# A change to a kernel

A Trainium2 kernel in Tile for eight cores. Each change is traced through the code before it is run; then its result is given, and at the end why.

## The inputs

From the reference program:

~~~python
D_MODEL = 1024
BATCH = 1
SEQ = 2048
DEPTH = 1
CHUNK = 64
QBLOCK = 128
EPS = 1e-6
NEG_INF = -1e30
DA_HEADS = 4
DA_QK_DIM = 64
DA_V_DIM = 128
DA_WIDTH = DA_HEADS * DA_V_DIM
GDN_HEADS = 4
GDN_K_DIM = 128
GDN_V_DIM = 128
GDN_WIDTH = GDN_HEADS * GDN_V_DIM
CONV_K = 4
GDN_CONV_DIM = 2 * GDN_HEADS * GDN_K_DIM + GDN_HEADS * GDN_V_DIM
N_BRANCH = 2
N_GROUPS = 4
EXPERTS_PER_GROUP = 8
N_EXPERTS = N_GROUPS * EXPERTS_PER_GROUP
TOP_K = 2
D_EXPERT = 512
MOE_BLOCK = 128
IN_SPLITS = [DA_HEADS * 2 * DA_QK_DIM, DA_HEADS * 2 * DA_QK_DIM, DA_HEADS * DA_V_DIM,
             GDN_HEADS * GDN_K_DIM, GDN_HEADS * GDN_K_DIM, GDN_HEADS * GDN_V_DIM, GDN_HEADS * GDN_V_DIM,
             GDN_HEADS, GDN_HEADS, N_BRANCH * D_MODEL]
D_IN = sum(IN_SPLITS)
kernel_name = 'hybrid_diffattn_gdn_hmoe_adaln'
~~~

The reference program's inputs, by name, type and shape, before any split over the cores:

~~~text
x: bfloat16 [1, 2048, 1024]
c: bfloat16 [1, 1024]
w_ada: bfloat16 [1, 1024, 6144]
b_ada: bfloat16 [1, 6144]
norm1_gain: bfloat16 [1, 1024]
w_in: bfloat16 [1, 1024, 5640]
da_q_norm: bfloat16 [1, 64]
da_k_norm: bfloat16 [1, 64]
da_lambda_q1: bfloat16 [1, 64]
da_lambda_k1: bfloat16 [1, 64]
da_lambda_q2: bfloat16 [1, 64]
da_lambda_k2: bfloat16 [1, 64]
da_out_norm: bfloat16 [1, 128]
gdn_conv: bfloat16 [1, 4, 1536]
gdn_a_log: bfloat16 [1, 4]
gdn_dt_bias: bfloat16 [1, 4]
gdn_out_norm: bfloat16 [1, 128]
w_branch_a: bfloat16 [1, 512, 1024]
w_branch_b: bfloat16 [1, 512, 1024]
w_out: bfloat16 [1, 1024, 1024]
norm2_gain: bfloat16 [1, 1024]
w_group: bfloat16 [1, 1024, 4]
b_group: bfloat16 [1, 4]
w_router: bfloat16 [1, 1024, 32]
b_router: bfloat16 [1, 32]
w1: bfloat16 [1, 32, 1024, 512]
w3: bfloat16 [1, 32, 1024, 512]
w2: bfloat16 [1, 32, 512, 1024]
~~~

## The kernel

This version passes the check below. Parts that the changes do not touch are left out, as marked.

~~~python
import math
import numpy as np
import ml_dtypes
import concourse.bass as bass
from concourse import mybir
from concourse.kernels.custom_comms import mesh
from concourse.libnrt import PhysicalAddress, get_dma_mask_from_physical, logical_to_physical_core_id
F = mybir.dt.float32
H = mybir.dt.float16
FR = mybir.dt.float32r
B = mybir.dt.bfloat16
I32 = mybir.dt.int32
U32 = mybir.dt.uint32
ACT = mybir.ActivationFunctionType
OP = mybir.AluOpType
AX = mybir.AxisListType
G8 = [list(range(8))]
EPS = 1e-6
def input_shard_spec():
    c8 = ("core_a", "core_b", "hbm")
    return {"w_ada": (None, None, c8), "b_ada": (None, c8)}
def _consts():
# ... lines 23 to 64 left out
def kernel(tc, ins, outs):
    nc = tc.nc
    dbg = {o.name: o for o in outs[1:]}
    V, S, T, P = nc.vector, nc.scalar, nc.tensor, nc.gpsimd
    pid = nc.partition_id()
# ... lines 70 to 78 left out
    es = ExitStack()
    with es:
        pc = es.enter_context(tc.sbuf_pool(name="pc", bufs=1))
        ps = es.enter_context(tc.psum_pool(name="ps", bufs=1))
        def psum(shape, dt=F, tag="mm", name="pst"):
            return ps.tile(shape, dt, tag=tag, bufs={"mm": 3, "tp": 1, "at": 3, "wm": 1}[tag], name=name)
        def warm(n=1):
            for _ in range(n):
                T.matmul(wmt[:], identb, csb[:, 256:768], start=True, stop=True)
        rows = pc.tile([96, 128], B, name="rows")
# ... lines 89 to 92 left out
        es_m = ExitStack()
        pm = es_m.enter_context(tc.sbuf_pool(name="pmod", bufs=1, side="right"))
        csb = pc.tile([128, 1280], B, name="csb")
        nc.sync.dma_start(csb[:, 0:128], d_cb[:, 0:128])
        wada = pm.tile([128, 8, 768], B, name="wada")
# ... lines 98 to 100 left out
        xo = pc.tile([128, 2, 1024], B, name="xo")
        xh = pm.tile([8, 1024], B, name="xh")
        for t in range(2):
            nc.sync.dma_start(xo[:, t, :], x[bass.ds(pid * 128 + t * 1024, 128), :])
        nc.sync.dma_start(xh[0:4, :], x[bass.ds(((pid + 7) % 8) * 128 + 124, 4), :])
        nc.sync.dma_start(xh[4:8, :], x[bass.ds(pid * 128 + 1020, 4), :])
        misc = pc.tile([128, 8], F, name="misc")
        nc.sync.dma_start(misc[:], d_misc[bass.ds(pid, 1), :, :].rearrange("o p f -> p (o f)"))
        cst = pc.tile([128, 642], F, name="cst")
        nc.scalar.dma_start(rows[22:30, :], ins["norm2_gain"][0, :].rearrange("(k p) -> k p", p=128))
# ... lines 111 to 115 left out
        ident_ = pc.tile([128, 128], F, name="ident_")
# ... lines 117 to 119 left out
        identr = pc.tile([128, 128], FR, name="identr")
        V.tensor_copy(identr[:], identb)
        identh = pc.tile([128, 128], H, name="identh")
        V.tensor_copy(identh[:], identb)
        ones2r = pc.tile([128, 2], FR, name="ones2r")
        V.memset(ones2r[:].bitcast(F), 1.0)
        half2r = pc.tile([128, 2], FR, name="half2r")
# ... lines 127 to 129 left out
        negh = pc.tile([128, 1], F, name="negh")
        V.memset(negh[:], -0.5)
        def rsq(dst, src, eps):
            V.tensor_scalar(dst, src, eps, None, OP.add)
            P.tensor_tensor(dst, dst, negh[0:dst.shape[0], :].to_broadcast(list(dst.shape)), OP.pow)
        def rsq_v(pool, dst, src, eps, tag):
            shp = list(dst.shape)
            xx, tf, ti = (pool.tile(shp, d, tag=tag + n, bufs=2, name=tag + n) for d, n in ((F, "x"), (F, "f"), (I32, "i")))
            V.tensor_scalar(xx[:], src, eps, None, OP.add)
            V.tensor_single_scalar(ti[:], xx[:].bitcast(I32), 1, OP.arith_shift_right)
            V.tensor_copy(tf[:], ti[:])
# ... lines 141 to 143 left out
            for n in range(3):
                V.scalar_tensor_tensor(tf[:], y, -0.5, y, OP.mult, OP.mult)
                V.tensor_tensor(tf[:], tf[:], xx[:], OP.mult)
                V.scalar_tensor_tensor(dst if n == 2 else y, tf[:], 1.5, y, OP.add, OP.mult)
        cols = pc.tile([128, 96], F, name="cols")
        pcol = psum([128, 96], B, tag="tp")
# ... lines 150 to 158 left out
        modc = pc.tile([128, 48], F, name="modc")
        th = pm.tile([128, 8], F, name="th")
        S.activation(th[:], cols[:, 0:8], ACT.Tanh, scale=0.5)
        sc = pm.tile([128, 8], F, name="sc")
        V.scalar_tensor_tensor(sc[:], th[:], 1.0, cols[:, 0:8], OP.add, OP.mult)
        V.tensor_scalar(sc[:], sc[:], 0.5, None, OP.mult)
        s2 = pm.tile([128, 8, 2], B, name="s2")
# ... lines 166 to 171 left out
        m6 = pm.tile([128, 6], F, name="m6")
        m12 = pm.tile([128, 12], F, name="m12")
# ... lines 174 to 177 left out
        m8 = pc.tile([128, 8, 6], F, name="m8")
        mesh.tile_mesh_allgather_device(tc, m8[:], m6[:], "R P F -> S P R F", replica_groups=G8)
        V.tensor_copy(modc[:], m8[:].rearrange("p r j -> p (r j)"))
        dta = pc.tile([128, 2], B, name="dta")
        lt = pc.tile([128, 4, 64], B, name="lt")
        A1 = pc.tile([128, 8], F, name="A1")
        V.scalar_tensor_tensor(A1[:], modc[:, 8:16], 1.0, cols[:, 14:22], OP.add, OP.mult)
        V.tensor_scalar(A1[:], A1[:], 32.0, None, OP.mult)
        A2 = pc.tile([128, 8], F, name="A2")
        es_r = ExitStack()
        recv = es_r.enter_context(tc.sbuf_pool(name="recv", bufs=1))
        RA = recv.tile([128, 8, 512], FR, name="RA")
        RV = recv.tile([128, 8, 260], H, name="RV")
        RB = recv.tile([128, 8, 520], H, name="RB")
        RG = RB[:, :, 512:520].bitcast(F)
        zt = pc.tile([128, 2, 512], H, name="zt")
        gt = pc.tile([128, 2, 2048], H, name="gt")
        es_w = ExitStack()
        pw = es_w.enter_context(tc.sbuf_pool(name="pw", bufs=1))
        hT = pw.tile([128, 8, 2, 132], H, name="hT")
        def xnorm(dst, src, n):
            junk = pm.tile([128, 1024], F, tag="junk", bufs=1, name="junk")
            ss = pm.tile([128, 1], F, tag="ss", bufs=3, name="ss")
            S.activation(junk[0:n, :], src, ACT.Square, accum_out=ss[0:n, :])
            rsq(ss[0:n, :], ss[0:n, :], 1024 * EPS)
            S.activation(dst, src, ACT.Copy, scale=ss[0:n, 0:1])
        xn = pm.tile([128, 2, 1024], F, name="xn")
        xhn = pm.tile([8, 1024], F, name="xhn")
# ... lines 206 to 211 left out
        for k2 in range(4):
# ... lines 213 to 217 left out
            for dk in range(2):
                k = 2 * k2 + dk
                if dk:
                    V.tensor_scalar(hT[:, k, :, 4:132], pt[:, dk, :, :], A1[:, k:k + 1], modc[:, k:k + 1], OP.mult, OP.add)
                else:
                    S.activation(hT[:, k, :, 4:132], pt[:, dk, :, :], ACT.Identity, scale=A1[:, k:k + 1], bias=modc[:, k:k + 1])
        for k in range(8):
# ... lines 225 to 227 left out
        V.tensor_scalar(A2[:], A2[:], 32.0, None, OP.mult)
        es_m.close()
        es_o = ExitStack()
        pC = es_o.enter_context(tc.sbuf_pool(name="pC", bufs=1, side="right"))
        recvC = pC.tile([128, 8, 384], H, name="recvC")
        wa = pC.tile([128, 4, 1024], B, name="wa")
        wbb = pC.tile([128, 4, 1024], B, name="wbb")
        wo = pC.tile([128, 8, 1024], B, name="wo")
        es_s = ExitStack()
        psnd = es_s.enter_context(tc.sbuf_pool(name="psnd", bufs=1, side="right"))
        def load_cols(c0, n=512, hold=None):
            wf = pw.tile([128, 8, 512], B, tag="wf", bufs=5, name="wf")
            for hh in range(2):
                if hold is not None:
                    V.tensor_copy(wf[0:1, hh * 4, 0:2], hold)
                nc.sync.dma_start(wf[:, hh * 4:hh * 4 + 4, 0:n], w_in[hh * 512:(hh + 1) * 512, c0:c0 + n].rearrange("(k p) f -> p k f", p=128))
            return wf
        def tokmm(wf, n, t):
            pq = psum([128, 512], tag="mm")
            for k in range(8):
                T.matmul(pq[:, 0:n], hT[:, k, t, 4:132], wf[:, k, 0:n], start=(k == 0), stop=(k == 7))
            return pq
        def gates_z(c, wf):
            for t in range(2):
                pq = tokmm(wf, 512, t)
                tt = pw.tile([128, 512], F, tag="tz", bufs=2, name="tz")
                S.activation(tt[:], pq[:], ACT.Tanh, scale=0.5)
                if c == 4:
                    V.scalar_tensor_tensor(zt[:, t, :], tt[:], 1.0, pq[:], OP.add, OP.mult)
                else:
                    V.tensor_scalar(gt[:, t, c * 512:(c + 1) * 512], tt[:], 0.5, 0.5, OP.mult, OP.add)
        gcol = lambda c: 3072 if c == 4 else 3592 + c * 512
        sendB = psnd.tile([128, 8, 520], H, tag="send", name="sendB")
        sendG = sendB[:, :, 512:520].bitcast(F)
        gv = sendG.rearrange("p (h t) e -> p t h e", t=2)
        for sec in range(3):
            wf = load_cols(1536 + sec * 512, hold=m8[0:1, 7, 0:2] if sec else None)
            if sec == 0:
                V.tensor_copy(cst[0:1, 0:2], m8[0:1, 7, 0:2])
                V.tensor_copy(csb[0:1, 128:130], m8[0:1, 7, 0:2])
            wg = load_cols(gcol((4, 0, 1)[sec]), hold=m8[0:1, 7, 0:2] if sec == 0 else None)
            if sec == 0:
                nc.sync.dma_start(cst[:], d_cf[:, :])
# ... lines 271 to 273 left out
            for hd in range(4):
# ... lines 275 to 278 left out
                y = pw.tile([128, 2, 128], F, tag="y", bufs=3, name="y")
# ... lines 280 to 282 left out
                tt = pw.tile([128, 2, 128], F, tag="tt", bufs=3, name="tt")
                S.activation(tt[:], y[:], ACT.Tanh, scale=0.5)
                if sec < 2:
                    dst = sendB[:, 2 * hd:2 * hd + 2, sec * 128:sec * 128 + 128]
                    V.scalar_tensor_tensor(dst, tt[:], 1.0, y[:], OP.add, OP.mult)
                    sq = pw.tile([128, 2, 128], FR, tag="sq", bufs=2, name="sq")
                    P.tensor_tensor(sq[:], dst, dst, OP.mult)
                    for t in range(2):
                        T.matmul(psc[:, hd, t, :], sq[:, t, :], ones2r[:], start=True, stop=True)
                    src, c0 = [sendB[:, 2 * hd + t, 128:256] for t in range(2)], 256
                else:
                    sv = pw.tile([128, 2, 128], H, tag="sv", bufs=2, name="sv")
                    V.scalar_tensor_tensor(sv[:], tt[:], 1.0, y[:], OP.add, OP.mult)
                    src, c0 = [sv[:, t, :] for t in range(2)], 384
                if sec:
                    pt = psum([128, 2, 128], H, tag="at")
                    for t in range(2):
                        T.transpose(pt[:, t, :], src[t], identh[:])
                    S.mul(sendB[:, 2 * hd:2 * hd + 2, c0:c0 + 128], pt[:], 1.0 if sec == 1 else 0.5)
                if hd == 1:
                    gates_z((4, 0, 1)[sec], wg)
# ... lines 304 to 307 left out
        for t in range(2):
            pq = tokmm(wf, 8, t)
            V.tensor_copy(gv[:, t, :, 0:2], pq[:, 0:8].rearrange("p (e h) -> p h e", e=2))
        mesh.tile_mesh_alltoall_device(tc, RB[:].bitcast(F), sendB[:].bitcast(F), replica_groups=G8)
        sendV = psnd.tile([128, 8, 260], H, name="sendV")
        sv4 = sendV[:].rearrange("p s (t d) -> p s t d", d=130)
# ... lines 314 to 316 left out
        for t in range(2):
            pq = tokmm(wf, 512, t)
            src = pq[:].rearrange("p (h d) -> p h d", d=128)
            dst = sv4[:, :, t, 0:128].rearrange("p (h m) d -> p h m d", m=2)
            V.tensor_copy(dst[:, :, 0, :], src)
            S.copy(dst[:, :, 1, :], src)
        mesh.tile_mesh_alltoall_device(tc, RV[:], sendV[:], replica_groups=G8)
        sendQ = psnd.tile([64, 8, 512], FR, tag="send", name="sendQ")
        wqk = [load_cols(0), load_cols(512)]
        for g in range(2):
            raw4 = pw.tile([128, 4, 256], F, tag="si4", bufs=2, name="raw4")
            psc = psum([128, 4, 2, 2], tag="tp")
            for s in range(4):
# ... lines 330 to 336 left out
                sq = pw.tile([128, 256], FR, tag="sq", bufs=2, name="sq")
# ... lines 338 to 340 left out
            rq = pw.tile([128, 16], F, tag="rq", bufs=2, name="rq")
            rsq_v(pw, rq[:], psc[:].rearrange("p s t e -> p (s t e)"), 64 * EPS, "rn")
            rqr = pw.tile([128, 16, 64], FR, tag="rqr2", bufs=1, name="rqr2")
            S.copy(rqr[:], rq[:].unsqueeze(2).to_broadcast([128, 16, 64]))
            for s in range(4):
# ... lines 346 to 350 left out
                V.scalar_tensor_tensor(sendQ[:, g * 4 + s, 256:512], raw4[64:128, s, :], cols[64:128, 80:81], prf[64:128, :], OP.mult, OP.mult)
        mesh.tile_mesh_alltoall_device(tc, RA[0:64, :, :], sendQ[:], replica_groups=G8)
        V.memset(RA[64:128, :, :].bitcast(F), 0.0)
        V.memset(RA[96:97, :, 256:512].bitcast(F), 1.0)
        nc.sync.dma_start(dta[:, 0:1], ins["gdn_dt_bias"][0, bass.ds(pid // 2, 1)].partition_broadcast(128))
        nc.sync.dma_start(dta[:, 1:2], ins["gdn_a_log"][0, bass.ds(pid // 2, 1)].partition_broadcast(128))
        for n, nm in enumerate(("da_lambda_q1", "da_lambda_k1", "da_lambda_q2", "da_lambda_k2")):
            nc.sync.dma_start(lt[:, n, :], ins[nm][0, :].partition_broadcast(128))
        am = recv.tile([128, 256], B, name="am")
        nc.sync.dma_start(am[:], d_cm[bass.ds(pid, 1), :, :].rearrange("o p f -> p (o f)"))
        nc.sync.dma_start(RA[64:65, :, :].rearrange("p r f -> p (r f)").bitcast(F), d_sl[bass.ds(pid, 1), :, :].rearrange("o p f -> p (o f)"))
        for c in (2, 3):
            gates_z(c, load_cols(gcol(c)))
        es_w.close()
        hold = RA[0:1, 7, 510:512].bitcast(F)
        for wt_, nm_, kk in ((wa, "w_branch_a", 4), (wbb, "w_branch_b", 4), (wo, "w_out", 8)):
            S.copy(wt_[0:1, 0, 0:2], hold)
            nc.sync.dma_start(wt_[:], ins[nm_][0].rearrange("(k p) f -> p k f", p=128))
        d_y = [nc.dram_tensor("d_y%d" % c, [2048, 512], B) for c in range(2)]
        d_yr = [nc.dram_tensor("d_yr%d" % c, [2048, 512], B) for c in range(2)]
        zr = pc.tile([128, 512], B, name="zr")
# ... lines 372 to 376 left out
        nlam = pc.tile([128, 1], F, name="nlam")
        with tc.sbuf_pool(name="plam", bufs=1) as pl:
            pr = pl.tile([128, 2, 64], F, name="pr")
            V.tensor_tensor(pr[:], lt[:, 0::2, :], lt[:, 1::2, :], OP.mult)
            sm = pl.tile([128, 2], F, name="sm")
            V.tensor_reduce(sm[:], pr[:], AX.X, OP.add)
            ex = pl.tile([128, 2], F, name="ex")
# ... lines 384 to 394 left out
        g2b = pc.tile([128, 1024], F, name="g2b")
        g1b = pC.tile([128, 1024], F, name="g1b")
        wr = pC.tile([128, 8, 36], B, name="wr")
# ... lines 398 to 401 left out
        rb = pC.tile([128, 36], B, name="rb")
        nc.sync.dma_start(rb[:, 0:32], ins["b_router"][0, :].partition_broadcast(128))
        nc.sync.dma_start(rb[:, 32:36], ins["b_group"][0, :].partition_broadcast(128))
        wrf = pC.tile([128, 8, 36], F, name="wrf")
        rbf = pC.tile([128, 36], F, name="rbf")
        def prepare():
            for dst, c0 in ((g1b, 16), (g2b, 40)):
                for hh in range(2):
                    pb = psum([128, 512], tag="tp")
                    for k in range(4):
                        T.matmul(pb[:, k * 128:(k + 1) * 128], modc[:, c0 + hh * 4 + k:c0 + hh * 4 + k + 1].to_broadcast([128, 128]), ident, start=True, stop=True)
                    S.copy(dst[:, hh * 512:(hh + 1) * 512], pb[:])
            P.tensor_copy(wrf[:], wr[:])
            pb = psum([128, 36], tag="tp")
# ... lines 416 to 420 left out
        sendC = psnd.tile([128, 8, 384], H, tag="send", name="sendC")
        es_g = ExitStack()
        pg = es_g.enter_context(tc.sbuf_pool(name="pg", bufs=1, side="right"))
        tri, blk = cst[:, 128:256], cst[:, 256:384]
        hm = [cst[:, 640:641], cst[:, 641:642]]
        onesf = pg.tile([128, 128], F, name="onesf")
        V.memset(onesf[:], 1.0)
        dtf = pg.tile([128, 2], F, name="dtf")
# ... lines 429 to 431 left out
        zb = pg.tile([128, 2, 8], F, name="zb")
        V.tensor_scalar(zb[:, 0, :], RG[:, :, 1], dtf[:, 0:1], None, OP.add)
        V.tensor_scalar(zb[:, 1, :], RG[:, :, 0], -1.0, None, OP.mult)
        ab = pg.tile([128, 2, 8], F, name="ab")
        S.activation(ab[:], zb[:], ACT.Abs)
        ln4 = pg.tile([128, 4, 8], F, name="ln4")
# ... lines 438 to 441 left out
        sp = pg.tile([128, 2, 8], F, name="sp")
        V.scalar_tensor_tensor(sp[:], zb[:], 0.0, ln4[:, 0:2, :], OP.max, OP.add)
        ggc = pg.tile([128, 8], F, name="ggc")
        V.tensor_scalar(ggc[:], sp[:, 0, :], dtf[:, 1:2], None, OP.mult)
        lnq = pg.tile([128, 8], F, name="lnq")
        V.tensor_scalar(lnq[:], ln4[:, 2, :], -0.5, -0.5 * math.log(128.0), OP.mult, OP.add)
        lnk = pg.tile([128, 8], F, name="lnk")
        V.tensor_scalar(lnk[:], ln4[:, 3, :], -0.5, None, OP.mult)
        gh = pg.tile([128, 2, 8], F, name="gh")
# ... lines 451 to 456 left out
        gcl = pg.tile([128, 16], F, name="gcl")
        gc, gl = gcl[:, 0:8], gcl[:, 8:16]
        egl = pg.tile([128, 2, 8], F, name="egl")
        V.tensor_copy(gcl[:], p1[:, 0:16])
        S.activation(egl[:].rearrange("p a t -> p (a t)"), p1[:, 16:32], ACT.Exp)
        row2 = pg.tile([128, 2, 8], F, name="row2")
        V.tensor_tensor(row2[:, 0, :], gc, lnq[:], OP.add)
        gk = pg.tile([128, 8], F, name="gk")
        V.tensor_tensor(gk[:], lnk[:], sp[:, 1, :], OP.subtract)
        V.tensor_tensor(row2[:, 1, :], gc, gk[:], OP.add)
        hl = pg.tile([128, 2, 2, 8], H, name="hl")
        V.tensor_copy(hl[:, :, 0, :], row2[:])
        V.tensor_tensor(hl[:, :, 1, :], row2[:], hl[:, :, 0, :], OP.subtract)
        nbc = pg.tile([128, 8], F, name="nbc")
        V.tensor_tensor(nbc[:], lnk[:], gc, OP.subtract)
        ex3 = pg.tile([128, 3, 8], F, name="ex3")
# ... lines 473 to 476 left out
        QD = pg.tile([128, 8, 128], FR, name="QD")
        KV = pg.tile([128, 8, 256], H, name="KV")
        QK = pg.tile([128, 8, 128], H, name="QK")
        kd = pg.tile([128, 8, 128], H, name="kd")
        TT = pg.tile([128, 8, 128], H, name="TT")
        wmt = psum([128, 512], tag="wm")
        es_g2 = ExitStack()
        pg2 = es_g2.enter_context(tc.sbuf_pool(name="pg2", bufs=1, side="right"))
        LT = pg2.tile([128, 8, 128], H, name="LT")
        Tm = pg2.tile([128, 8, 128], H, name="Tm")
        P.tensor_copy(Tm[:], ident.unsqueeze(1).to_broadcast([128, 8, 128]))
        P.tensor_copy(TT[:], ident.unsqueeze(1).to_broadcast([128, 8, 128]))
        for q4 in range(2):
            sl4 = slice(q4 * 4, q4 * 4 + 4)
            def rowb(pb, n, more):
                for t in range(4):
                    for e in range(2):
                        T.matmul(pb[:, t, :], hl[:, n, e, q4 * 4 + t:q4 * 4 + t + 1].to_broadcast([128, 128]), identh[:], start=(e == 0), stop=(e == 1 and not more))
                    if more:
                        T.matmul(pb[:, t, :], identb, csb[:, 128:256], start=False, stop=True)
            dts = []
            for n in range(2):
                pb = psum([128, 4, 128], tag="mm")
                rowb(pb, n, True)
                DT = pg2.tile([128, 4, 128], F, tag="DT%d" % n, bufs=2, name="DT")
# ... lines 502 to 506 left out
            er = pg2.tile([128, 4, 128], F, tag="er", bufs=2, name="er")
# ... lines 508 to 516 left out
            P.tensor_tensor(QD[:, sl4, :], RB[:, sl4, 0:128], er[:], OP.mult)
        for n, (dst, c0) in enumerate(((kd[:], 256), (KV[:, :, 0:128], 256), (KV[:, :, 128:256], 384))):
            for q4 in range(2):
                sl4 = slice(q4 * 4, q4 * 4 + 4)
                P.tensor_tensor(dst[:, sl4, :], RB[:, sl4, c0:c0 + 128], ex3[:, n, sl4].unsqueeze(2).to_broadcast([128, 4, 128]), OP.mult)
        for n in range(6):
            for q4 in range(2):
                sl4 = slice(q4 * 4, q4 * 4 + 4)
                LM = pg2.tile([128, 4, 128], H, tag="LM", bufs=3, name="LM")
                V.tensor_tensor(LM[:], LT[:, sl4, :], csb[:, 256 + n * 128:384 + n * 128].unsqueeze(1).to_broadcast([128, 4, 128]), OP.mult)
# ... lines 527 to 529 left out
                X = pg2.tile([128, 4, 128], H, tag="X", bufs=2, name="X")
# ... lines 531 to 540 left out
                V.tensor_tensor(TT[:, sl4, :], TT[:, sl4, :], py[:], OP.subtract)
        es_g2.close()
        pg3 = es_g2.enter_context(tc.sbuf_pool(name="pg3", bufs=1, side="right"))
        uu = pg3.tile([128, 8, 128], H, name="uu")
        AT = pg3.tile([128, 16, 128], FR, name="AT")
        G = pg3.tile([128, 8, 128], FR, name="G")
        St = pg3.tile([128, 17, 256], FR, name="St")
        for t in range(8):
            pu = psum([128, 256], tag="mm")
            T.matmul(pu[:], TT[:, t, :], KV[:, t, :], start=True, stop=True)
            wf_ = pg3.tile([128, 128], H, tag="wf_", bufs=2, name="wf_")
# ... lines 552 to 558 left out
            for a in range(2):
                V.scalar_tensor_tensor(AT[:, 2 * t + a, :], ident, egl[:, a, t:t + 1], (pA1[:] if a else pA[:, 0, :]), OP.mult, OP.subtract)
            V.tensor_tensor(QD[:, t, :], QD[:, t, :].bitcast(F), pA[:, 2, :], OP.subtract)
        V.memset(St[:, 0, 0:128].bitcast(F), 0.0)
# ... lines 563 to 569 left out
        SE = pg3.tile([128, 8, 128], F, name="SE")
        mesh.tile_mesh_allgather_device(tc, SE[:], St[:, 16, 0:128].bitcast(F), "R P F -> S P R F", replica_groups=G8)
        for t in range(8):
            pG = psum([128, 128], tag="mm")
# ... lines 574 to 581 left out
        Sin = pg3.tile([128, 128], FR, name="Sin")
        V.tensor_scalar(Sin[:], SE[:, bass.ds((pid // 2) * 2, 1), :].rearrange("p o f -> p (o f)"), misc[:, 5:6], None, OP.mult)
        for t in range(8):
            pf_ = psum([128, 128], tag="tp")
# ... lines 586 to 590 left out
        with tc.sbuf_pool(name="pat", bufs=1) as pt_:
            mx = pt_.tile([128, 16, 4], F, name="mx")
            nm = pt_.tile([128, 16], F, name="nm")
            V.memset(mx[:], -3e38)
            def grp(n, off, c, m):
                t, r0 = c // 2, (c % 2) * 4
                return RA[0:n, r0:r0 + m, off + t * 128:off + t * 128 + 128]
            def scores_max(g):
                for i in range(4 * g, 4 * g + 4):
                    for c in range(g + 1):
                        m = 4 if c < g else i - 4 * g + 1
                        n = m * 128
                        pq = psum([128, 512], tag="at")
                        last = c == g
                        T.matmul(pq[:, 0:n].rearrange("p (m f) -> p m f", f=128), qs(128, i), grp(128, 256, c, m), start=True, stop=not last)
                        if last:
                            T.matmul(pq[:, n - 128:n], identb, am[:, 0:128], start=False, stop=True)
# ... lines 608 to 611 left out
                nr = pt_.tile([4, 128], FR, tag="nr", bufs=2, name="nr")
# ... lines 613 to 615 left out
            def attend(g):
                PT = []
                for kt in range(4 * g + 4):
                    d = max(0, kt - 4 * g)
                    pq = psum([128, 512], tag="at")
                    t, r0 = g // 2, (g % 2) * 4
                    T.matmul(pq[:, d * 128:512].rearrange("p (m f) -> p m f", f=128), ks(128, kt), RA[:, r0 + d:r0 + 4, t * 128:t * 128 + 128], start=True, stop=kt < 4 * g)
                    if kt >= 4 * g:
                        T.matmul(pq[:, d * 128:(d + 1) * 128], identb, am[:, 128:256], start=False, stop=True)
                    e = pt_.tile([128, 512], H, tag="PT%d" % (npt[0] % 24), bufs=1, name="PT")
# ... lines 626 to 628 left out
                for rr_ in range(4):
# ... lines 630 to 633 left out
                    il = pt_.tile([128, 1], F, tag="il", bufs=3, name="il")
# ... lines 635 to 637 left out
            for g in range(4):
                if g < 3:
                    scores_max(g + 1)
                attend(g)
        es_g2.close()
        es_g.close()
        mesh.tile_mesh_alltoall_device(tc, recvC[:], sendC[:], replica_groups=G8)
        es_s.close()
        es_r.close()
        if "d_C" in dbg:
            nc.sync.dma_start(dbg["d_C"][:, :, :], recvC[:])
        if "stop2" in dbg:
            return
        rall = pc.tile([128, 8, 8], F, name="rall")
        gidx = pc.tile([128, 4], U32, name="gidx")
        px1 = es.enter_context(tc.sbuf_pool(name="px1", bufs=1))
        x1 = px1.tile([128, 2, 1024], F, name="x1")
        xb = px1.tile([128, 2, 1024], B, name="xb")
        pay = px1.tile([128, 2, 4], F, name="pay")
        d_hall = nc.dram_tensor("d_hall", [2048, 1024], B)
        es_1 = ExitStack()
        pwm = es_1.enter_context(tc.sbuf_pool(name="pwm", bufs=1))
        w1 = pwm.tile([128, 32, 512], B, name="w1")
        w3 = pwm.tile([128, 32, 512], B, name="w3")
        for j in range(4):
            S.copy(w1[0:1, j * 8, 0:2], recvC[0:1, 7, 382:384])
            S.copy(w3[0:1, j * 8, 0:2], recvC[0:1, 7, 382:384])
            nc.sync.dma_start(w1[:, j * 8:(j + 1) * 8, :], ins["w1"][0, bass.ds(pid + 8 * j, 1), :, :].rearrange("o (k p) f -> p (o k) f", p=128))
            nc.sync.dma_start(w3[:, j * 8:(j + 1) * 8, :], ins["w3"][0, bass.ds(pid + 8 * j, 1), :, :].rearrange("o (k p) f -> p (o k) f", p=128))
        with tc.sbuf_pool(name="po", bufs=1, side="right") as po_:
            ab2 = po_.tile([128, 2, 1024], F, name="ab2")
            for n, src in enumerate((A2[:, 0:8], modc[:, 24:32])):
                for hh in range(2):
                    pb = psum([128, 512], tag="at")
                    for k in range(4):
                        T.matmul(pb[:, k * 128:(k + 1) * 128], src[:, hh * 4 + k:hh * 4 + k + 1].to_broadcast([128, 128]), ident, start=True, stop=True)
                    V.tensor_copy(ab2[:, n, hh * 512:(hh + 1) * 512], pb[:])
            oaT = po_.tile([128, 4, 256], H, name="oaT")
            obT = po_.tile([128, 4, 256], H, name="obT")
            rv = recvC[:].rearrange("p (h m) f -> p h m f", m=2)
            for t in range(2):
                oa = po_.tile([128, 4, 128], F, tag="oa", bufs=2, name="oa")
                V.scalar_tensor_tensor(oa[:], rv[:, :, 1, t * 128:t * 128 + 128], nlam[:, 0:1], rv[:, :, 0, t * 128:t * 128 + 128], OP.mult, OP.add)
                ob = rv[:, :, t, 256:384]
                ss = po_.tile([128, 8], F, tag="ss8", bufs=2, name="ss8")
                sq = po_.tile([128, 4, 128], F, tag="sq8", bufs=2, name="sq8")
                jk = po_.tile([128, 128], F, tag="jk", bufs=2, name="jk")
# ... lines 685 to 689 left out
                fin = po_.tile([128, 8], F, tag="fin", bufs=2, name="fin")
# ... lines 691 to 693 left out
                oah = po_.tile([128, 4, 128], H, tag="oah", bufs=2, name="oah")
                obh = po_.tile([128, 4, 128], H, tag="obh", bufs=2, name="obh")
                zv = zt[:, t, :].rearrange("p (h d) -> p h d", d=128)
                for h in range(4):
                    V.scalar_tensor_tensor(obh[:, h, :], ob[:, h, :], ss[:, 4 + h:5 + h], zv[:, h, :], OP.mult, OP.mult)
                    V.tensor_scalar(oah[:, h, :], oa[:, h, :], ss[:, h:h + 1], None, OP.mult)
                for src, dst, gcol in ((oah, oaT, 78), (obh, obT, 79)):
                    pt = psum([128, 4, 128], H, tag="tp")
                    for h in range(4):
                        T.transpose(pt[:, h, :], src[:, h, :], identh[:])
                    S.activation(dst[:, :, t * 128:(t + 1) * 128], pt[:], ACT.Copy, scale=cols[:, gcol:gcol + 1])
            mT = po_.tile([128, 8, 256], H, name="mT")
            x1r = po_.tile([128, 2, 8, 128], F, name="x1r")
            gxf = po_.tile([128, 4], F, name="gxf")
            def send_rows(t):
                mesh.tile_mesh_allgather_device(tc, d_hall[t * 1024:(t + 1) * 1024, :].rearrange("(r p) f -> p r f", p=128), xb[:, t, :], "R P F -> S P R F", replica_groups=G8)
            for t in range(2):
                ma = po_.tile([128, 2, 1024], H, tag="ma", bufs=2, name="ma")
                for c in range(2):
                    cs = slice(c * 512, (c + 1) * 512)
                    pa_ = psum([128, 512], tag="mm")
                    pb = psum([128, 512], tag="mm")
                    for k in range(4):
                        T.matmul(pa_[:], oaT[:, k, t * 128:(t + 1) * 128], wa[:, k, cs], start=(k == 0), stop=(k == 3))
                    for k in range(4):
                        T.matmul(pb[:], obT[:, k, t * 128:(t + 1) * 128], wbb[:, k, cs], start=(k == 0), stop=(k == 3))
                    V.tensor_tensor(ma[:, 0, cs], gt[:, t, cs], pa_[:], OP.mult)
                    V.tensor_tensor(ma[:, 1, cs], gt[:, t, 1024 + c * 512:1536 + c * 512], pb[:], OP.mult)
                for hh in range(2):
                    pt = psum([128, 4, 128], tag="tp")
                    for k in range(4):
                        ks_ = slice((hh * 4 + k) * 128, (hh * 4 + k + 1) * 128)
                        for n in range(2):
                            T.matmul(pt[:, k, :], ma[:, n, ks_], identh[:], start=(n == 0), stop=(n == 1))
                    S.copy(mT[:, hh * 4:hh * 4 + 4, t * 128:(t + 1) * 128], pt[:])
                for c in range(2):
                    cs = slice(c * 512, (c + 1) * 512)
                    pm_ = psum([128, 512], tag="mm")
                    for k in range(8):
                        T.matmul(pm_[:], mT[:, k, t * 128:(t + 1) * 128], wo[:, k, cs], start=(k == 0), stop=(k == 7))
                    tg = po_.tile([128, 512], F, tag="tg", bufs=2, name="tg")
                    V.tensor_tensor(tg[:], pm_[:], g1b[:, cs], OP.mult)
                    P.tensor_tensor(x1[:, t, cs], tg[:], xo[:, t, cs], OP.add)
                junk = po_.tile([128, 1024], B, tag="junk2", bufs=2, name="junk2")
                ssx = po_.tile([128, 1], F, tag="ssx", bufs=2, name="ssx")
                S.activation(junk[:], x1[:, t, :], ACT.Square, accum_out=ssx[:])
                rsq(ssx[:], ssx[:], 1024 * EPS)
                xs = po_.tile([128, 1024], F, tag="xs", bufs=1, name="xs")
# ... lines 742 to 753 left out
                lg = po_.tile([128, 36], F, tag="lg", bufs=2, name="lg")
                V.scalar_tensor_tensor(lg[:], pl_[:], ssx[:, 0:1], rbf[:], OP.mult, OP.add)
                sm = po_.tile([128, 12], F, tag="rsm", bufs=2, name="rsm")
# ... lines 757 to 763 left out
                v8 = po_.tile([128, 8], F, tag="v8", bufs=2, name="v8")
                i8 = po_.tile([128, 8], U32, tag="i8", bufs=2, name="i8")
# ... lines 766 to 774 left out
                e7 = po_.tile([128, 2], U32, tag="e7", bufs=2, name="e7")
# ... lines 776 to 778 left out
            pidx = po_.tile([128, 1], F, name="pidx")
            V.tensor_copy(pidx[:], csb[:, 1168:1169])
            V.tensor_scalar(gxf[:], gxf[:], pidx[:, 0:1], None, OP.add)
            V.tensor_copy(gidx[:], gxf[:])
            mesh.tile_mesh_allgather_device(tc, rall[:], pay[:].rearrange("p t f -> p (t f)"), "R P F -> S P R F", replica_groups=G8)
            send_rows(1)
        es_o.close()
        if "d_x1" in dbg:
            nc.sync.dma_start(dbg["d_x1"][:, :, :], x1[:])
# ... lines 788 to 790 left out
        NB = 7
        with tc.sbuf_pool(name="pe", bufs=1, side="right") as pe:
            w2 = pe.tile([128, 16, 1024], B, name="w2")
            rl = rall[:].rearrange("p r (t f) -> p (r t) f", f=4)
            M4 = pe.tile([128, 4, 16], F, name="M4")
            Mb = pe.tile([128, 2, 4, 16], F, name="Mb")
# ... lines 797 to 800 left out
            onesf = pe.tile([128, 128], F, name="onesf2")
# ... lines 802 to 806 left out
            tot = pe.tile([128, 64], F, name="tot")
            V.tensor_copy(tot[:], pp[:, 64:128])
            d0 = pe.tile([128, 4, 16], F, name="d0")
            V.memset(d0[:], 1.0)
            V.memset(d0[:, :, 0:1], 0.0)
            inc = pe.tile([128, 4, 16], F, name="inc")
            V.tensor_tensor_scan(inc[:].rearrange("p j t -> p (j t)"), d0[:].rearrange("p j t -> p (j t)"), tot[:], 0.0, OP.mult, OP.add)
            nblk = pe.tile([128, 4], F, name="nblk")
            cmpt = pe.tile([128, 4, 16], F, name="cmpt")
            thr = pe.tile([128, 16], F, name="thr")
# ... lines 817 to 819 left out
            bend = pe.tile([128, 4], F, name="bend")
            one4 = pe.tile([128, 4], F, name="one4")
            V.memset(one4[:], 1.0)
            V.tensor_tensor_scan(bend[:], one4[:], nblk[:], 0.0, OP.mult, OP.add)
            bst = pe.tile([128, 4], F, name="bst")
            V.tensor_tensor(bst[:], bend[:], nblk[:], OP.subtract)
            V.tensor_scalar(bst[:], bst[:], 128.0, None, OP.mult)
            pos = pe.tile([128, 4, 16], F, name="pos")
# ... lines 828 to 832 left out
            ms = pe.tile([128, 2, 16], F, name="ms")
            wt = pe.tile([128, 2, 16], F, name="wt")
# ... lines 835 to 837 left out
            gs = pe.tile([128, 16], F, name="gs")
            V.tensor_reduce(gs[:], pos[:].rearrange("p j t -> p t j"), AX.X, OP.add)
            V.tensor_scalar(gs[:], gs[:], -1.0, None, OP.add)
            bex_ = pe.tile([128, 20, 4], F, name="bex_")
            V.tensor_tensor(bex_[:], cst[:, 512:532].unsqueeze(2).to_broadcast([128, 20, 4]), bend[:].unsqueeze(1).to_broadcast([128, 20, 4]), OP.is_ge)
            be_ = pe.tile([128, 24], F, name="be_")
            V.tensor_reduce(be_[:, 0:20], bex_[:], AX.X, OP.add)
            V.tensor_scalar(be_[:, 0:20], be_[:, 0:20], 3.0, None, OP.min)
            V.tensor_scalar(be_[:, 20:21], bend[:, 3:4], float(-NB), 0.0, OP.add, OP.max)
            bei = pe.tile([128, 24], I32, name="bei")
            V.tensor_copy(bei[:, 0:21], be_[:, 0:21])
            vals = pe.tile([128, 16, 6], B, name="vals")
# ... lines 850 to 855 left out
            gi_ = pe.tile([128, 3, 16], I32, name="gi_")
# ... lines 857 to 859 left out
            sb_ = pe.tile([128, 2, 16], F, name="sb_")
            V.tensor_copy(sb_[:], gi_[:, 1:3, :])
            OH = pe.tile([128, 16, 128], B, name="OH")
            ohs = lambda e, r: e.tensor_tensor(OH[:, r, :], cst[:, 512:640].unsqueeze(1).to_broadcast([128, r.stop - r.start, 128]), sb_[:, 0, r].unsqueeze(2).to_broadcast([128, r.stop - r.start, 128]), OP.is_equal)
            def table(nb, bsrc, tag):
                bq = pe.tile([128, 16, nb], B, name="bq" + tag)
                V.tensor_tensor(bq[:], bsrc.unsqueeze(1).to_broadcast([128, 16, nb]), sb_[:, 1, :].unsqueeze(2).to_broadcast([128, 16, nb]), OP.is_equal)
                vb = pe.tile([128, 16, nb, 6], B, name="vb" + tag)
                P.tensor_tensor(vb[:], bq[:].unsqueeze(3).to_broadcast([128, 16, nb, 6]), vals[:].unsqueeze(2).to_broadcast([128, 16, nb, 6]), OP.mult)
                if not tag:
                    ohs(V, slice(0, 16))
                pv = psum([128, nb * 6], tag="tp")
                for t in range(16):
                    T.matmul(pv[:], OH[:, t, :], vb[:, t, :, :].rearrange("p b v -> p (b v)"), start=(t == 0), stop=(t == 15))
                sl = pe.tile([128, nb, 6], F, name="sl" + tag)
                V.tensor_copy(sl[:], pv[:].rearrange("p (b v) -> p b v", v=6))
                fx = pe.tile([128, 4, nb], F, name="fx" + tag)
                V.scalar_tensor_tensor(fx[:, 0, :], sl[:, :, 1], 128.0, sl[:, :, 2], OP.mult, OP.add)
                ix = pe.tile([128, 2, nb], U32, name="ix" + tag)
# ... lines 879 to 884 left out
                return fx, ix
            fx, ix = table(NB, cst[:, 512:512 + NB], "")
            def gather(gcol, tag="xg", bufs=NB):
                xg = pe.tile([128, 1024], B, tag=tag, bufs=bufs, name="xg")
                P.indirect_dma_start(out=xg[:], out_offset=None, in_=d_hall[:, :], in_offset=bass.IndirectOffsetOnAxis(ap=gcol, axis=0))
                return xg
            def turned(xg):
                pt = psum([128, 8, 128], B, tag="tp")
                for k in range(8):
                    T.transpose(pt[:, k, :], xg[:, k * 128:(k + 1) * 128], identb)
                xT = pe.tile([128, 8, 128], B, tag="xT", bufs=2, name="xT")
                S.copy(xT[:], pt[:])
                return xT
            def up(xT, ev):
                p1 = psum([128, 512], tag="mm")
                p3 = psum([128, 512], tag="at")
                for p_, w_ in ((p1, w1), (p3, w3)):
                    for k in range(8):
                        T.matmul(p_[:], xT[:, k, :], w_[:, bass.ds(ev * 8 + k, 1), :].rearrange("p o f -> p (o f)"), start=(k == 0), stop=(k == 7))
                th = pe.tile([128, 512], F, tag="th", bufs=2, name="th")
                S.activation(th[:], p1[:], ACT.Silu)
                hid = pe.tile([128, 512], B, tag="hid", bufs=2, name="hid")
                V.tensor_tensor(hid[:], th[:], p3[:], OP.mult)
                return hid
            def turn(hid, tag="hT2", bufs=NB):
                pt2 = psum([128, 4, 128], B, tag="wm")
                for k in range(4):
                    T.transpose(pt2[:, k, :], hid[:, k * 128:(k + 1) * 128], identb)
                hT2 = pe.tile([128, 4, 128], B, tag=tag, bufs=bufs, name="hT2")
                V.tensor_copy(hT2[:], pt2[:])
                return hT2
            def down(hT2, wts, ev, c, wcol, scol):
                py = psum([128, 512], tag="at")
                for k in range(4):
                    T.matmul(py[:], hT2[:, k, :], (wts[:, k, c * 512:(c + 1) * 512] if isinstance(ev, int) else wts[:, bass.ds(ev * 4 + k, 1), c * 512:(c + 1) * 512].rearrange("p o f -> p (o f)")), start=(k == 0), stop=(k == 3))
                yo = pe.tile([128, 512], B, tag="yo", bufs=6, name="yo")
                V.scalar_tensor_tensor(yo[:], py[:], wcol, g2b[:, c * 512:(c + 1) * 512], OP.mult, OP.mult)
                ii = P.indirect_dma_start(out=d_y[c][:, :], out_offset=bass.IndirectOffsetOnAxis(ap=scol, axis=0), in_=yo[:], in_offset=None, bounds_check=2047, oob_is_err=False)
                ii = ii.ins
                if not isinstance(ev, int):
                    tc.declare_no_dep(ii, group="sc%d" % c, reason="distinct rows") if scs[c] else None
                    tc.add_to_no_dep_group("sc%d" % c, ii)
                    scs[c] = True
            scs = [False, False]
            load_ev = lambda col: nc.values_load(col, engines=[mybir.EngineType.PE], min_val=0, max_val=3, skip_runtime_bounds_check_because="clamped to 0..3 above")
            nx = nc.values_load(bei[0:1, 20:21], min_val=0, max_val=19 - NB, skip_runtime_bounds_check_because="at most 19 blocks hold 2048 slots of 4 experts")
            bnum = pe.tile([128, 1], F, name="bnum")
            V.memset(bnum[:], float(NB))
            with tc.For_i(0, nx, 1) as iv:
                ev = load_ev(bei[0:1, bass.ds(iv + NB, 1)])
                fxd, ixd = table(1, bnum[:], "d")
                V.tensor_scalar(bnum[:], bnum[:], 1.0, None, OP.add)
                w2d = pe.tile([128, 4, 1024], B, tag="w2d", bufs=1, name="w2d")
                evd = nc.values_load(bei[0:1, bass.ds(iv + NB, 1)], engines=[mybir.EngineType.SP], min_val=0, max_val=3, skip_runtime_bounds_check_because="clamped to 0..3 above")
                nc.sync.dma_start(w2d[:], ins["w2"][0, bass.ds(pid + evd * 8, 1), :, :].rearrange("o (k p) f -> p (o k) f", p=128))
                hTd = turn(up(turned(gather(ixd[:, 0, 0:1], "xgd", 1)), ev), "hT2d", 1)
                for c in range(2):
                    down(hTd, w2d, 0, c, fxd[:, 2, 0:1], ixd[:, 1, 0:1])
            xgs = [gather(ix[:, 0, b:b + 1]) for b in range(NB)]
            for j in range(4):
                P.tensor_copy(w2[0:1, j * 4, 0:2], xgs[NB - 1][0:1, 0:2])
                nc.sync.dma_start(w2[:, j * 4:(j + 1) * 4, :], ins["w2"][0, bass.ds(pid + 8 * j, 1), :, :].rearrange("o (k p) f -> p (o k) f", p=128))
            evs, hTs, prev = [], [], None
            dn = lambda b, c: down(hTs[b], w2, evs[b], c, fx[:, 2, b:b + 1], ix[:, 1, b:b + 1])
            xTs = [turned(xgs[0])]
            for b in range(NB):
                evs.append(load_ev(bei[0:1, b:b + 1]))
                if b + 1 < NB:
                    xTs.append(turned(xgs[b + 1]))
                hid = up(xTs[b], evs[b])
                if prev is not None:
                    hTs.append(turn(prev))
                prev = hid
                if b > 2:
                    dn(b - 3, 0)
            dn(NB - 3, 0)
            hTs.append(turn(prev))
            dn(NB - 2, 0)
            dn(NB - 1, 0)
            yrs = []
            def fetch(c):
                ys_ = []
                for t in range(2):
                    for n in range(2):
                        yy = pe.tile([128, 512], B, tag="ya", bufs=8, name="ya")
                        P.indirect_dma_start(out=yy[:], out_offset=None, in_=d_yr[c][:, :], in_offset=bass.IndirectOffsetOnAxis(ap=gidx[:, 2 * t + n:2 * t + n + 1], axis=0))
                        ys_.append(yy)
                yrs.append(ys_)
            for c in range(2):
                if c:
                    for b in range(NB):
                        dn(b, 1)
                    fetch(0)
                mesh.tile_mesh_alltoall_device(tc, d_yr[c][:, :].rearrange("(s p j) f -> p s (j f)", s=8, p=128), d_y[c][:, :].rearrange("(s p j) f -> p s (j f)", s=8, p=128), "R P S F -> S P R F", replica_groups=G8)
            es_1.close()
            pev = es.enter_context(tc.sbuf_pool(name="pev", bufs=1))
            every = [pev.tile([128, 8, 1024], B, name="every%d" % c) for c in range(2)]
            with tc.collective(replica_groups=G8, shared_outs=[e[:] for e in every], sems=2) as cc:
                for c in range(2):
                    cs = slice(c * 512, (c + 1) * 512)
                    if c:
                        fetch(1)
                    for t in range(2):
                        ys = pe.tile([128, 512], F, tag="ys", bufs=2, name="ys")
                        V.tensor_tensor(ys[:], yrs[c][2 * t][:], x1[:, t, cs], OP.add)
                        V.tensor_tensor(every[c][:, 0, t * 512:(t + 1) * 512], ys[:], yrs[c][2 * t + 1][:], OP.add)
                    for arm in tc.SwitchCoreId([mybir.EngineType.Pool], n=512):
                        rank = arm.logical % 8
                        src = int(arm) % 128
                        dst = logical_to_physical_core_id(arm.logical - rank, arm.node_id_4, trn_type="TRN2")
                        if rank:
                            pa = PhysicalAddress.from_phys(dst, node_id=arm.node_id_4)
                            cc.remote_dma(every[c][:, rank, :], every[c][:, 0, :], remote_sem=cc.sems[c], pid=pa.pnc, routing_id=pa.rid, dma_engine_mask=get_dma_mask_from_physical(src, dst))
                        else:
                            if not c:
                                cc.wait_entry_barrier(synchronizes=[every[c][:]])
                            n = 0
                            for r in range(1, 8):
                                p = logical_to_physical_core_id(arm.logical + r, arm.node_id_4, trn_type="TRN2")
                                n += bin(get_dma_mask_from_physical(p, src)).count("1")
                            cc.wait_inc(cc.sems[c], n, acquire=[every[c][:]])
            with tc.If(pid == 0):
                for c in range(2):
                    cs = slice(c * 512, (c + 1) * 512)
                    for t in range(2):
                        nc.sync.dma_start(outs[0][0][t * 1024:(t + 1) * 1024, cs].rearrange("(r p) f -> p r f", r=8), every[c][:, :, t * 512:(t + 1) * 512])
~~~

## The check

Each version is built for the chip and then run in the instruction-level simulator with its race detector on. The run must end, and the outputs must be finite and agree with the reference within bounds. A version can fail by a data race, a semaphore race, a deadlock, NaN or inf, wrong values, a read of memory that it has not written, or a refusal by the build. The simulator fills memory that was never written with NaN and refuses most reads of bytes that still belong to an earlier tile. Tile gives a tile its slot at its first write; tiles of one tag take their slots in the order in which the code first writes them, while other ready work may be reordered; a deadlock over slots is found when the kernel is built.

## Change 1, to the kernel above

~~~diff
--- before.py
+++ after.py
@@ -970,41 +970,45 @@
                         P.indirect_dma_start(out=yy[:], out_offset=None, in_=d_yr[c][:, :], in_offset=bass.IndirectOffsetOnAxis(ap=gidx[:, 2 * t + n:2 * t + n + 1], axis=0))
                         ys_.append(yy)
                 yrs.append(ys_)
-            for c in range(2):
-                if c:
-                    for b in range(NB):
-                        dn(b, 1)
-                    fetch(0)
+            def back(c):
                 mesh.tile_mesh_alltoall_device(tc, d_yr[c][:, :].rearrange("(s p j) f -> p s (j f)", s=8, p=128), d_y[c][:, :].rearrange("(s p j) f -> p s (j f)", s=8, p=128), "R P S F -> S P R F", replica_groups=G8)
-            es_1.close()
-            pev = es.enter_context(tc.sbuf_pool(name="pev", bufs=1))
-            every = [pev.tile([128, 8, 1024], B, name="every%d" % c) for c in range(2)]
-            with tc.collective(replica_groups=G8, shared_outs=[e[:] for e in every], sems=2) as cc:
-                for c in range(2):
-                    cs = slice(c * 512, (c + 1) * 512)
-                    if c:
-                        fetch(1)
+            def to_rank0(c):
+                cs = slice(c * 512, (c + 1) * 512)
+                ev_ = every[c]
+                with tc.collective(replica_groups=G8, shared_outs=[ev_[:]], sems=1, alternate_barrier_sems=True) as cc:
                     for t in range(2):
                         ys = pe.tile([128, 512], F, tag="ys", bufs=2, name="ys")
                         V.tensor_tensor(ys[:], yrs[c][2 * t][:], x1[:, t, cs], OP.add)
-                        V.tensor_tensor(every[c][:, 0, t * 512:(t + 1) * 512], ys[:], yrs[c][2 * t + 1][:], OP.add)
+                        V.tensor_tensor(ev_[:, 0, t * 512:(t + 1) * 512], ys[:], yrs[c][2 * t + 1][:], OP.add)
                     for arm in tc.SwitchCoreId([mybir.EngineType.Pool], n=512):
                         rank = arm.logical % 8
                         src = int(arm) % 128
                         dst = logical_to_physical_core_id(arm.logical - rank, arm.node_id_4, trn_type="TRN2")
                         if rank:
                             pa = PhysicalAddress.from_phys(dst, node_id=arm.node_id_4)
-                            cc.remote_dma(every[c][:, rank, :], every[c][:, 0, :], remote_sem=cc.sems[c], pid=pa.pnc, routing_id=pa.rid, dma_engine_mask=get_dma_mask_from_physical(src, dst))
+                            cc.remote_dma(ev_[:, rank, :], ev_[:, 0, :], remote_sem=cc.sems[0], pid=pa.pnc, routing_id=pa.rid, dma_engine_mask=get_dma_mask_from_physical(src, dst))
                         else:
-                            if not c:
-                                cc.wait_entry_barrier(synchronizes=[every[c][:]])
+                            cc.wait_entry_barrier(synchronizes=[ev_[:]])
                             n = 0
                             for r in range(1, 8):
                                 p = logical_to_physical_core_id(arm.logical + r, arm.node_id_4, trn_type="TRN2")
                                 n += bin(get_dma_mask_from_physical(p, src)).count("1")
-                            cc.wait_inc(cc.sems[c], n, acquire=[every[c][:]])
+                            cc.wait_inc(cc.sems[0], n, acquire=[ev_[:, 1:8, :]])
+            back(0)
+            for b in range(NB):
+                dn(b, 1)
+                if b == NB - 4:
+                    fetch(0)
+            es_1.close()
+            pev = es.enter_context(tc.sbuf_pool(name="pev", bufs=1))
+            every = [pev.tile([128, 8, 1024], B, name="every%d" % c) for c in range(2)]
+            to_rank0(0)
+            back(1)
+            fetch(1)
+            to_rank0(1)
             with tc.If(pid == 0):
                 for c in range(2):
                     cs = slice(c * 512, (c + 1) * 512)
-                    for t in range(2):
-                        nc.sync.dma_start(outs[0][0][t * 1024:(t + 1) * 1024, cs].rearrange("(r p) f -> p r f", r=8), every[c][:, :, t * 512:(t + 1) * 512])
+                    for r0, r1 in ((1, 8), (0, 1)) if c else ((0, 8),):
+                        for t in range(2):
+                            nc.sync.dma_start(outs[0][0][t * 1024 + r0 * 128:t * 1024 + r1 * 128, cs].rearrange("(r p) f -> p r f", p=128), every[c][:, r0:r1, t * 512:(t + 1) * 512])
~~~

### Trace

1. The diff, in order.
 - The `for c in range(2)` loop around the return exchange becomes `back(c)`: d_y[c] to d_yr[c], same access patterns.
 - The single collective (`sems=2`, both `every` tiles) becomes `to_rank0(c)`: one collective per half, `shared_outs=[ev_[:]]`, `sems=1`, `alternate_barrier_sems=True`.
 - `wait_entry_barrier` loses its `if not c`. The remote semaphore becomes `cc.sems[0]`. The acquire shrinks to `ev_[:, 1:8, :]`.
 - The order becomes `back(0)`; seven `dn(b, 1)` with `fetch(0)` after b = 3; close `es_1`; allocate `every`; `to_rank0(0)`; `back(1)`; `fetch(1)`; `to_rank0(1)`.
 - The output store is rewritten with p=128, and half 1 is split into ranks 1..7 and rank 0.

2. Names and closures. `to_rank0` uses `every`, `yrs`, `x1` and `pe`. `every` is bound before the first call. `fetch(0)` appends the first list and `fetch(1)` the second, so yrs[0] and yrs[1] hold halves 0 and 1 when read. `ev_` shadows nothing used later; `evs` and `ev` differ in name. This closes.

3. Does `fetch(0)` in the middle of the downs read d_yr[0] early, or block the scatters for ever? With NB = 7 the call follows b = 3. Its four gathers read d_yr[0], which `back(0)` writes before in program order, and Tile tracks that tensor. The remaining dn(4..6, 1) scatters write d_y[1], an unrelated tensor. If the gathers sit ahead of those scatters on the Pool queue, they wait for exchange 0. That exchange needs each core's d_y[0], whose last scatter is `dn(NB - 1, 0)`, written before it. No core's exchange 0 needs a `dn(b, 1)` scatter. No cycle appears.

4. Slots. `ya` has bufs=8; fetch(0) takes 4 and fetch(1) takes 4, eight in all, so no slot is reused. `yo` has bufs=6: each scatter frees one. The mid-loop gathers can delay the scatters of b = 4, 5, 6, but those need three more slots, released by scatters already ahead on Pool. `ys` has bufs=2: trips are (c0,t0), (c0,t1), (c1,t0), (c1,t1), and each is read by the next V instruction. This closes. SBUF does not grow: `every` is still 2 × 8 × 1024 × 2 = 32 KiB per partition, from a pool opened after `es_1.close()` as before.

5. Is d_y[1] complete when `back(1)` reads it? All seven `dn(b, 1)` and the dynamic loop's scatters precede it in the code. The no-dependency group `sc1` relaxes only scatters against one another; the exchange is not added to it. Tile therefore makes it wait. The Trainium skill warns that DMAs on one queue are unordered without the completion semaphore; the generated wait supplies this.

6. The new cross-core order. On ranks 1..7 the Pool arm sends half 0 and goes on; on rank 0 it waits for the entry barrier and then the seven senders. Could rank 0 be waiting for half 0 while a sender waits for rank 0 in exchange 1? Each sender's half-0 remote DMA is written before `back(1)` in the same program. That send needs fetch(0), x1 and the entry barrier, none of which depends on exchange 1. Rank 0's entry precedes its own wait. After rank 0's count is met it joins exchange 1. No cycle.

7. Counts. For rank r the sender passes `get_dma_mask_from_physical(src, dst)`; rank 0 sums the bits of the masks for r = 1..7 with the same argument order, sender first. `n` is recomputed per call. Each half owns one semaphore through its own `cc`, so `cc.sems[0]` is in range for `sems=1`. Could half 1's increments meet half 0's wait? A half-1 send needs fetch(1), which needs exchange 1, which needs rank 0's data. Rank 0 writes its half-0 wait before `back(1)`, and both are placed on Pool or through it. The entry barrier of the second collective is a further gate.

8. Are the barrier semaphores safe when there are two collectives with an exchange between? Without alternation, a fast sender that has left half 0 could signal the next barrier while a slow core has not used the previous signal. `alternate_barrier_sems=True` names a second set for this case, and every rank runs both collectives in the same order. Rank 0 now calls `wait_entry_barrier` in both, so the second barrier is consumed too; keeping `if not c` would have left it unconsumed. How the builder picks the sets, and how the mesh calls share them, is not printed; the Trainium skill does not say. This remains a residual risk, not a finding.

9. Remote landing against earlier memory. The `every` tiles reuse space of w1 and w3. Rank 0 signals entry for `shared_outs=[ev_[:]]`, and `synchronizes=[ev_[:]]` covers the whole of each tile. V writes `ev_[:, 0, ...]`; remote writes land in slots 1..7, disjoint from slot 0.

10. Does the smaller acquire leave slot 0 unordered at the output store? Slot 0 is written only by rank 0's own V instructions, t = 0 at columns 0:512 and t = 1 at 512:1024. Tile orders the store after them. Slots 1..7 come only from senders, and `acquire=[ev_[:, 1:8, :]]` covers exactly these. Half 0's single store reads slots 0..7 and depends on both. Other ranks never read slots 1..7, since the store is under `tc.If(pid == 0)`.

11. Output rows. Half 0, t = 1: rows 1024..2047, p = 128 gives r = 8. Half 1, t = 0: (1, 8) gives rows 128..1023, r = 7; (0, 1) gives rows 0..127, r = 1. The pieces are disjoint and cover 1024 rows. Row r·128+p comes from rank r, as `pid * 128 + t * 1024` loaded it. The `for ... in A if c else B` iterates over the chosen tuple. The shapes [128, 7, 512] and [128, 1, 512] match their sources.

12. Weighing. No certain fault was found. The riskiest new access is the second collective's remote write into `every[1]` on rank 0; it is closed by the second collective's entry barrier together with the alternated barrier semaphores, and its read by `cc.wait_inc(cc.sems[0], n, acquire=[ev_[:, 1:8, :]])`. Should the forecast fail, a semaphore race in the barriers would be the likeliest form. The forecast is a pass.

Verdict before the run: it passes the check (chance of passing: 73 in 100).

### Result

The version passed the check.

## Why change 1 passed

A near version failed with a semaphore race:

~~~text
concourse.bass_interp.WorkerRaceCondition: Worker process crashed during simulation: 1 (exit code 1), 2 (exit code 1), 3 (exit code 1), 4 (exit code 1), 5 (exit code 1), 7 (exit code 1), 8 (exit code 1)
[cut]
~~~

From that version to this one:

~~~diff
--- before.py
+++ after.py
@@ -976,5 +976,5 @@
                 cs = slice(c * 512, (c + 1) * 512)
                 ev_ = every[c]
-                with tc.collective(replica_groups=G8, shared_outs=[ev_[:]], sems=1) as cc:
+                with tc.collective(replica_groups=G8, shared_outs=[ev_[:]], sems=1, alternate_barrier_sems=True) as cc:
                     for t in range(2):
                         ys = pe.tile([128, 512], F, tag="ys", bufs=2, name="ys")
~~~

The change turns one collective with one entry barrier into two collectives, `to_rank0(0)` and `to_rank0(1)`. The place most likely to break is the barrier between them. No printed data access orders a core's `back(1)` behind a peer's first barrier: it reads `d_y[1]` and writes `d_yr[1]`, which the first collective does not touch. `cc.wait_inc` by default executes nothing and holds no engine; it stands in rank 0's arm alone, so it does not separate the two on the other ranks either.

`alternate_barrier_sems=True` is what keeps this right. By its name, it gives consecutive collectives different barrier semaphores; how the builder assigns them is not printed. The near version differs from this one in that argument alone, and ended in `WorkerRaceCondition`, a semaphore race. The printed message is cut and names no pair. Likely, an increment for the second barrier could reach a semaphore with nothing ordering it after the wait or clear for the first, or after the increments which that wait counted; the detector reports such a remote increment whether it lands before or after the wait.

The rule comes from the two runs and the code. The kernel before the change had one `tc.collective` here, with `wait_entry_barrier` called only for `not c`, so the return to rank 0 used one entry barrier; whether the mesh calls share its semaphores is not printed. Data counts are separate per half: each call has its own `cc`, and its acquire covers slots 1 to 7, while slot 0 is local.

The trace in hindsight. The forecast was right. Step 8 decided it, naming `alternate_barrier_sems=True` as the guard; it rested on unprinted builder behaviour, as it says, and the near version's race supports it.

Step 6 is false where it says rank 0 "waits for the entry barrier and then the seven senders" and "After rank 0's count is met it joins exchange 1": `cc.wait_inc` without `block_collective=True` holds no engine, and in this kernel exchange 1 is not held by that count; later reads and writes of `ev_[:, 1:8, :]` are. Its finding of no cycle stands.

Step 7 is false in the same way where it says of the half-0 wait and `back(1)` that "both are placed on Pool or through it": the default `cc.wait_inc` is no Pool instruction and orders nothing before exchange 1. What separates the two counts is the step's other point, that each half has its own `cc` and semaphore.

Step 10's "Half 0's single store" is two stores, one per `t`.

The simulator pass settles the doubts about cross-core deadlock, counts and output rows for the simulator only; no chip run is shown.

To carry over. When one collective is split into two, check whether anything orders the second entry barrier behind every peer's wait for the first, or behind the increments which that wait counted, and if not, that the two do not share barrier semaphores; a default `wait_inc` in one rank's arm gives the other ranks no such order.
